# A change to a kernel

A Trainium2 kernel in raw Bass. Each change is traced through the code before it is run; then its result is given, and at the end why.

## The inputs

From the reference program:

~~~python
D_MODEL = 1024
BATCH = 1
SEQ = 256
DEPTH = 2
GRID_W = 64
CTX_LEN = 256
CONV_CH = 256
CONV_WIDTH = 31
NAT_HEADS = 4
NAT_HEAD_DIM = 64
NAT_W = NAT_HEADS * NAT_HEAD_DIM
NAT_KH = 8
NAT_KW = 16
FNET_GROUPS = 4
FNET_GROUP_DIM = 64
FNET_W = FNET_GROUPS * FNET_GROUP_DIM
GQA_Q_HEADS = 8
GQA_KV_HEADS = 2
GQA_HEAD_DIM = 64
GQA_Q_W = GQA_Q_HEADS * GQA_HEAD_DIM
GQA_KV_W = GQA_KV_HEADS * GQA_HEAD_DIM
GQA_WINDOW = 128
GQA_BLOCK = 128
ROPE_BASE = 10000.0
PEER_HEADS = 8
PEER_N_KEYS = 128
PEER_N_EXPERTS = PEER_N_KEYS * PEER_N_KEYS
PEER_TOPK = 16
PEER_D_KEY = 256
PEER_CHUNK = 128
N_BRANCH = 4
LN_EPS = 1e-5
NEG_INF = -1e30
DEEPNORM_ALPHA = (2 * DEPTH) ** 0.25
DEEPNORM_BETA = (8 * DEPTH) ** -0.25
IN_SIZES = (2 * CONV_CH, NAT_W, NAT_W, NAT_W, FNET_W, GQA_Q_W, GQA_KV_W, GQA_KV_W, N_BRANCH * D_MODEL)
IN_TOTAL = sum(IN_SIZES)
kernel_name = "hybrid_parallel_branch_peer_diffusion_block"
_drawn_inputs = setup_inputs
def setup_inputs(seed: int = 0) -> dict:
    key = jax.random.key(seed)
    ks = jax.random.split(key, 28)
    f32 = jnp.float32
    D = D_MODEL
    L = DEPTH
    def nrm(k, shape, s):
        return jax.random.normal(k, shape, f32) * s
    return {
        "x": nrm(ks[0], (BATCH, SEQ, D), 1.0),
        "c": nrm(ks[1], (BATCH, D), 1.0),
        "ctx": nrm(ks[2], (BATCH, CTX_LEN, D), 1.0),
        "c_ctx": nrm(ks[3], (D,), 1.0),
        "w_ada": nrm(ks[4], (L, D, 6 * D), D ** -0.5),
        "b_ada": nrm(ks[5], (L, 6 * D), 0.01),
        "w_in": nrm(ks[6], (L, D, IN_TOTAL), D ** -0.5),
        "b_in": nrm(ks[7], (L, IN_TOTAL), 0.01),
        "conv_w": nrm(ks[8], (L, CONV_WIDTH, CONV_CH), CONV_WIDTH ** -0.5),
        "conv_b": nrm(ks[9], (L, CONV_CH), 0.01),
        "conv_ln_g": 1.0 + nrm(ks[10], (L, CONV_CH), 0.1),
        "conv_ln_b": nrm(ks[11], (L, CONV_CH), 0.01),
        "nat_rpb": nrm(ks[12], (L, NAT_HEADS, 2 * NAT_KH - 1, 2 * NAT_KW - 1), 0.1),
        "gqa_sink": nrm(ks[13], (L, GQA_Q_HEADS), 1.0),
        "w_branch_a": nrm(ks[14], (L, CONV_CH, D), CONV_CH ** -0.5),
        "w_branch_b": nrm(ks[15], (L, NAT_W, D), NAT_W ** -0.5),
        "w_branch_c": nrm(ks[16], (L, FNET_W, D), FNET_W ** -0.5),
        "w_branch_d": nrm(ks[17], (L, GQA_Q_W, D), GQA_Q_W ** -0.5),
        "w_out": nrm(ks[18], (L, D, D), D ** -0.5 * DEEPNORM_BETA),
        "ln1_g": 1.0 + nrm(ks[19], (L, D), 0.1),
        "ln1_b": nrm(ks[20], (L, D), 0.01),
        "peer_wq": nrm(ks[21], (L, D, PEER_HEADS * PEER_D_KEY), D ** -0.5),
        "peer_k1": nrm(ks[22], (L, PEER_HEADS, PEER_N_KEYS, PEER_D_KEY // 2), (PEER_D_KEY // 2) ** -0.5),
        "peer_k2": nrm(ks[23], (L, PEER_HEADS, PEER_N_KEYS, PEER_D_KEY // 2), (PEER_D_KEY // 2) ** -0.5),
        "peer_u": nrm(ks[24], (L, PEER_N_EXPERTS, D), D ** -0.5),
        "peer_v": nrm(ks[25], (L, PEER_N_EXPERTS, D), DEEPNORM_BETA),
        "ln2_g": 1.0 + nrm(ks[26], (L, D), 0.1),
        "ln2_b": nrm(ks[27], (L, D), 0.01),
    }
def setup_inputs(seed=0):
    import zlib
    import numpy as np
    out = dict(_drawn_inputs(seed))
    spreads = {}
    factors = {'b_in': 4.754,
     'conv_b': 16.24,
     'conv_ln_b': 22.208,
     'nat_rpb': 5.342,
     'gqa_sink': 8.0,
     'ln2_b': 2.857}
    for name, (base, spread) in spreads.items():
        noise = np.random.default_rng([zlib.crc32(name.encode()), seed]).standard_normal(out[name].shape)
        drawn = base * np.exp(spread * noise) if base else spread * noise
        out[name] = __import__('jax').numpy.asarray(drawn.astype(out[name].dtype))
    for name, factor in factors.items():
        out[name] = (out[name] * factor).astype(out[name].dtype)
    return out
~~~

## The kernel

This version passes the check below. Parts that the changes do not touch are left out, as marked.

~~~python
import concourse.bass as bass
from concourse import mybir
from contextlib import ExitStack
F32 = mybir.dt.float32
BF16 = mybir.dt.bfloat16
U32 = mybir.dt.uint32
ALU = mybir.AluOpType
ACT = mybir.ActivationFunctionType
AX = mybir.AxisListType.X
D = 1024
P = 128
TOK = 256
TT = TOK // P
KD = D // P
# ... lines 15 to 24 left out
HEADS, TOPK, NKEY = 8, 16, 128
# ... lines 26 to 32 left out
C_NV, C_GQ, C_GK, C_GV, C_GATE = 8, 12, 16, 17, 18
# ... lines 34 to 41 left out
TILE = 2 * D
# ... lines 43 to 51 left out
    def __init__(self, layer, stream, units, own, tiles=tuple(range(TT)), weights=None):
        self.l, self.s, self.units, self.own, self.tiles, self.weights = layer, stream, units, own, tiles, weights
# ... lines 54 to 57 left out
        self.l, self.s, self.f, self.front, self.early, self.apart = layer, stream, f, front, early, apart
# ... lines 59 to 80 left out
SCRIPT = [("ada", 0, 0, 4), ("norm", KV0), ("ada", 0, 4, 8), ("norm", FL0), ("front", KV0), ("front", FL0),
          ("back", BL0),
          ("norm", FC0), ("front", FC0), ("back", BC0),
          ("after", 0, 0, SLACK), ("residual", LAT0, 0), ("after", 0, 1, SLACK), ("residual", LAT0, 1),
          ("norm", FL1), ("front", FL1), ("early", BL1),
          ("after", 1, 0, SLACK), ("residual", CTX0, 0), ("norm", KV1A), ("front", KV1A),
          ("after", 1, 1, 0), ("residual", CTX0, 1),
          ("norm", KV1B), ("front", KV1B), ("back", BL1),
          ("after", 2, 0, SLACK), ("residual", LAT1, 0), ("after", 2, 1, 0), ("residual", LAT1, 1)]
SHARE = {"ada": 1.0, "ln": 1.5, "unit": 0.9, "fft": 0.9, "rope": 1.2, "job": 2.0, "conv": 1.3, "gate": 1.1, "out": 0.9,
         "sum": 1.5, "rows": 2.5, "wq": 0.95, "sel": 2.5, "res": 2.0,
# ... lines 92 to 94 left out
class Weave:
# ... lines 96 to 100 left out
    def run(self, parts, experts, tile_ready=None):
        credit = 0.0
        for what, *args in SCRIPT:
# ... lines 104 to 121 left out
            if what == "residual":
# ... lines 123 to 126 left out
    def add(self, ins):
        self.n += 1
        ins.then_inc(self.sem, 1)
        return ins
    def wait(self):
        self.eng.wait_ge(self.sem, self.n)
    def link(self, ins):
        self.add(ins)
        self.wait()
def attention_jobs():
    return [(br, c, qt) for br, pairs in ((0, NAT_H // 2), (1, GQA_H // 2)) for c in range(pairs) for qt in range(TT)]
JOBS = attention_jobs()
NORM_COUNTS = dict(stat=1, std=1, xn=TT)
TURN_COUNTS = dict(xnT=TT, u_ready=TT)
LN_COUNTS = {**NORM_COUNTS, **TURN_COUNTS}
CONV_COUNTS = dict(conv_done=1, cmean=1, csq=1, cvar=1, cstd=1, cnorm=1, ya=1)
# ... lines 143 to 153 stand in the diff
    if r.own:
        n["unit"] += 6
        n["unit_act"] += 6
        if r.s == 0:
            n.update(ropemm=1, roped=1)
    return n
def build(nc, x, ctx, ccols, cols_c, w_ada, w_rows, w_in, w_gate, w_out, w_q, w_key, b_in, nat_bias, gqa_sink, peer_uv0, peer_uv1,
          ident_c, wave_c, band_c, iota_c, strip_c, out):
    es = ExitStack()
    with es:
# ... lines 164 to 167 left out
        def part(of, at, shape, dt=F32):
# ... lines 169 to 182 left out
        scratch = sb("scratch", [P, TT, D])
        W = sb("W", [P, NW, SLOT])
        X = sb("X", [P, 2, TT, D])
# ... lines 186 to 196 left out
        ident = sb("ident", [P, P])
# ... lines 198 to 208 left out
        gT = sb("gT", [P, 2, TOK])
        eT = sb("eT", [P, 2, TOK], U32)
# ... lines 211 to 218 left out
        mv = sb("mv", [P, TT, 2])
        sd = sb("sd", [P, TT])
# ... lines 221 to 234 left out
        scr = scratch[:, :, :].rearrange("p t d -> p (t d)")
# ... lines 236 to 256 left out
        isel_a = part(mix, 2 * TILE - 2 * HEADS * TOPK, [2, HEADS * TOPK])
# ... lines 258 to 271 left out
        ts = part(small, 1024, [HEADS, TOPK])
# ... lines 273 to 279 left out
        PS = es.enter_context(nc.psum_tensor("PS", [P, 8 * 512], F32))
        kept_gates = nc.dram_tensor("kept_gates", [KD, P, KEPT * TOK], F32, kind="Internal").ap()
        xrows = nc.dram_tensor("xrows", [3, TT, 2, GRP, NR, 3, D // 2], BF16, kind="Internal").ap()
        def bank(i, a=0, b=512):
            return PS[:, i * 512 + a:i * 512 + b]
        def two(i):
            return PS[:, i * 512:(i + 2) * 512]
# ... lines 287 to 320 left out
            def at(self, n, v):
                return v + self.base.get(n, 0)
        at_of = {}
# ... lines 324 to 361 left out
        def y_of(f, tt):
            return ysb[:, :] if tt == 0 else scratch[:, 1, :] if f == CTX0 else y_second
# ... lines 364 to 374 left out
        def _(sp):
# ... lines 376 to 400 left out
            def ada(l, lo, hi):
                for i in range(lo, hi):
                    wtile(ada_p, i + 1, w_ada[i])
                    if l == 0 and i == 2:
                        sp.dma_start(X[:, 1], ctx[0].rearrange("(t p) d -> p t d", p=P)).then_inc(x_land[1], 16)
                    if l == 0 and i == 7:
                        layer_rows(0)
                        sp.dma_start(X[:, 0], x[0].rearrange("(t p) d -> p t d", p=P)).then_inc(x_land[0], 16)
# ... lines 409 to 439 left out
            def back(b):
# ... lines 441 to 459 left out
                    wtile(a["wo"], a.at("wo", 2 * t + 2), w_out[l, t])
# ... lines 461 to 468 left out
                for t in range(8):
                    wtile(a["wo"], a.at("wo", KD + 2 * t + 2), w_q[l, t])
                    if t == 2:
                        sp.wait_ge(a["xnT"], a.at("xnT", TT))
                        sp.dma_start(scr, w_key[l]).then_inc(a["kT_land"], 16)
            def early(b):
                a, before = at_of["early", b], at_of["back", BC0]
                sp.wait_ge(before["sel_s"], before.at("sel_s", 2 * TT))
# ... lines 477 to 480 left out
            def residual(f, tt):
                if f == LAT1:
                    a = at_of["residual", f]
                    sp.wait_ge(a["x_new"], a.at("x_new", tt + 1))
                    sp.dma_start(out[0, tt * P:(tt + 1) * P], X[:, 0, tt, :]).then_inc(out_s, 16)
# ... lines 486 to 493 left out
        def _(pool):
# ... lines 495 to 531 left out
            def front(r):
                for tt in r.tiles:
                    yield "ln"
                if r.own:
                    taps[r] = convolve(r)
                for n in range(len(r.units)):
                    for half in range(2):
                        yield "unit"
                        if r.own and n >= 5:
                            next(taps[r], None)
                if r is FL1:
                    yield "sel"
                    yield TILE_READY
                if r.own:
# ... lines 546 to 567 left out
            def back(b):
# ... lines 569 to 582 left out
                if b.apart:
# ... lines 584 to 586 left out
                    for q in range(8):
                        yield "sel"
# ... lines 589 to 600 left out
                for q in range(8):
                    yield "sel"
                yield TILE_READY
            def residual(f, tt):
                for q in range(3):
                    yield "res"
            weave = woven["pool"] = Weave()
            asked = [0]
            def ask(n):
                q, n = n // TOK, n % TOK
                f = ORDER[q]
# ... lines 612 to 618 stand in the diff
                if whole >= SLOTS:
                    pool.wait_ge(weighed, (whole - SLOTS) // GRP + 1)
                if b.apart and n < SLOTS:
                    pool.wait_ge(a["wo"], a.at("wo", KD + 16 + 2 * n + 2))
                t = token(n // GRP, n % GRP)
                slot, _ = slot_of(q, n)
                pool.indirect_dma_start(ring[:, slot, :], None, (peer_uv0, peer_uv1)[b.l],
                                        bass.IndirectOffsetOnAxis(eT[:, f % 2, t:t + 1], 0)).then_inc(expert_land[slot], 16)
# ... lines 627 to 634 left out
            weave.run(dict(ada=ada, norm=norm, front=front, early=early, back=back, residual=residual), experts(), ask_ahead)
        @block.tensor
        def _(pe):
# ... lines 638 to 670 left out
            def transposes(a, normed, tiles=tuple(range(TT))):
                for n, tt in enumerate(tiles):
                    pe.wait_ge(normed["xn"], normed.at("xn", n + 1))
                    for k in range(KD):
                        last = T.transpose(bank(2 + 2 * tt + k // 4, (k % 4) * P, (k % 4 + 1) * P),
                                           scratch[:, tt, k * P:(k + 1) * P], ident[:, :])
                    last.then_inc(a["xnT"], 1)
                    yield "ln"
            def row(at, col):
                for k in range(KD):
                    last = T.matmul(bank(at + k // 4, (k % 4) * P, (k % 4 + 1) * P),
                                    col[:, k:k + 1].to_broadcast([P, P]), ident[:, :], start=True, stop=True)
                return last
            front_slots = {}
            def front(r):
                a = at_of["front", r]
# ... lines 687 to 689 left out
                yield from transposes(a, at_of["norm", r], r.tiles)
# ... lines 691 to 721 left out
                if r is FL1:
                    b = at_of["back", BC0]
                    pe.wait_ge(b["sel"], b.at("sel", TT))
                    T.transpose(bank(5, 0, P), isel_s[:, 0, :], ident[:, :])
                    T.transpose(bank(5, P, 2 * P), ts[:, :, :].rearrange("p h k -> p (h k)"), ident[:, :])\
                        .then_inc(b["selT"], 1)
                    pe.wait_ge(b["sel_s"], b.at("sel_s", 2 * TT))
# ... lines 729 to 830 left out
            def turned(at, src):
                for k in range(KD):
                    last = T.transpose(bank(at + k // 4, (k % 4) * P, (k % 4 + 1) * P), src(k), ident[:, :])
                return last
            def apart(b, a):
# ... lines 836 to 838 left out
                row(4, cols[:, l, R_L1:R_L1 + KD]).then_inc(a["rowp"], 1)
                row(6, cols[:, l, R_L1 + KD:R_L1 + 2 * KD]).then_inc(a["rowp"], 1)
                pe.wait_ge(a["xn"], a.at("xn", 1))
                turned(2, lambda k: scratch[:, 0, k * P:(k + 1) * P]).then_inc(a["xnT"], 1)
# ... lines 843 to 845 left out
                keys = part(W[:, arrived(), :], 0, [SEG, NKEY])
                def unit(tt, u):
# ... lines 848 to 850 left out
                    if n >= 2:
                        pe.wait_ge(a["wo_s"], a.at("wo_s", KD + n - 1))
# ... lines 853 to 856 left out
                    last.then_inc(a["wo"], 1)
                def scores(tt, c):
                    n = 4 * tt + c
                    pe.wait_ge(a["wo_s"], a.at("wo_s", KD + 16 * tt + 4 * c + 4))
                    if n == 0:
                        pe.wait_ge(a["x_mid"], a.at("x_mid", TT))
# ... lines 863 to 868 left out
                for u in range(16):
# ... lines 870 to 872 left out
                    if u == 6:
                        pe.wait_ge(a["xn"], a.at("xn", TT))
                        pe.wait_ge(a["xread"], a.at("xread", 1))
                        turned(0, lambda k: scratch[:, 1, k * P:(k + 1) * P]).then_inc(a["xnT"], 1)
                for u in range(16):
                    unit(1, u)
                    if u == 0:
# ... lines 880 to 891 stand in the diff
                    yield "late"
                pe.wait_ge(a["sc_s"], a.at("sc_s", 8))
                for q in range(8):
                    if q == 7:
                        pe.wait_ge(a["sel"], a.at("sel", TT))
                        T.transpose(bank(5, 0, P), isel[:, 0, :], ident[:, :])
                        T.transpose(bank(5, P, 2 * P), ts[:, :, :].rearrange("p h k -> p (h k)"), ident[:, :])\
                            .then_inc(a["selT"], 1)
                        pe.wait_ge(a["sel_s"], a.at("sel_s", 2 * TT))
                    yield "sel"
# ... lines 902 to 904 left out
            def back(b):
                a, l, s = at_of["back", b], b.l, b.s
# ... lines 907 to 969 left out
                for n in range(KD):
                    if n % 2 == 0:
                        slot = arrived()
                    if n >= 4:
                        pe.wait_ge(a["wo_s"], a.at("wo_s", n - 3))
# ... lines 975 to 979 left out
                    last.then_inc(a["wo"], 1)
                    yield "out"
                pe.wait_ge(a["wo_s"], a.at("wo_s", KD))
# ... lines 983 to 991 left out
                for q in range(2):
                    pe.wait_ge(a["rsum"], a.at("rsum", q + 1))
                    row(2 + 2 * q, cols[:, l, R_L1 + q * KD:R_L1 + (q + 1) * KD]).then_inc(a["rowp"], 1)
                yield "sum"
                yield "sum"
                pe.wait_ge(a["x_mid"], a.at("x_mid", TT))
# ... lines 998 to 1005 left out
                for u in range(21):
                    if u < 16:
# ... lines 1008 to 1011 left out
                        if u >= 2:
                            pe.wait_ge(a["wo_s"], a.at("wo_s", KD + u - 1))
# ... lines 1014 to 1019 left out
                        last.then_inc(a["wo"], 1)
                    else:
                        yield "wq"
                    if u >= 4 and (u % 4 == 1 and u < 16 or u == 16):
                        c = (u - 1) // 4 - 1 if u < 16 else 3
                        pe.wait_ge(a["wo_s"], a.at("wo_s", KD + 4 * c + 4))
                        if c == 0:
                            pe.wait_ge(a["kT_land"], a.at("kT_land", 16))
# ... lines 1028 to 1037 left out
                for q in range(8):
                    if q == 7:
                        pe.wait_ge(a["sel"], a.at("sel", 1))
                        T.transpose(bank(4, 0, P), isel[:, 0, :], ident[:, :])
                        T.transpose(bank(4, P, 2 * P), ts[:, :, :].rearrange("p h k -> p (h k)"), ident[:, :])\
                            .then_inc(a["selT"], 1)
                        pe.wait_ge(a["sel_s"], a.at("sel_s", 2))
                    yield "sel"
                yield TILE_READY
            def residual(f, tt):
                a = at_of["residual", f]
                l, s = OF[f].l, OF[f].s
                r0, r1, r2 = row_banks(f, tt)
# ... lines 1051 to 1054 left out
                row(r1, cols[:, l, R_L2:R_L2 + KD]).then_inc(a["rows2"], 1)
                yield "res"
                pe.wait_ge(a["y_mixed"], a.at("y_mixed", tt + 1))
                if r2 == r1:
                    pe.wait_ge(a["y_scaled"], a.at("y_scaled", tt + 1))
                row(r2, cols[:, l, R_L2 + KD:R_L2 + 2 * KD]).then_inc(a["rows2"], 1)
                pe.wait_ge(a["x_new"], a.at("x_new", tt + 1))
                yield "res"
            def experts():
                for q, f in enumerate(ORDER):
# ... lines 1065 to 1079 left out
                    for n in range(TOK):
                        g, k = n // GRP, n % GRP
                        whole = q * TOK + n
                        if n == 0:
                            pe.wait_ge(a["sel_s"], a.at("sel_s", 2))
# ... lines 1085 to 1111 left out
        def _(act):
            A = nc.scalar.activation
            act.wait_ge(first, 16 * 4)
            act.wait_ge(set_up, 7)
            A(silu_c[:, :, 0:2], cc[:, :, :], ACT.Silu).then_inc(silu_s, 1)
            for s_ in range(2):
                act.wait_ge(crow_p, s_ + 1)
                A(crow[:, s_, :], two(6 * s_), ACT.Copy).then_inc(crow_s, 1)
            def ada_copy(l, i, pb):
# ... lines 1121 to 1123 left out
                A(stage_c[:, i % 2, :], bank(pb, 0, 2 * P), ACT.Copy).then_inc(ada_c, 1)
# ... lines 1125 to 1133 left out
            def spread(a, n, tiles, t0=0):
                act.wait_ge(a["stat"], a.at("stat", n + 1))
                A(sd[:, t0:t0 + tiles], mv[:, t0:t0 + tiles, 1:2].rearrange("p t a -> p (t a)"), ACT.Sqrt, bias=eps[:, 0:1])\
                    .then_inc(a["std"], 1)
# ... lines 1138 to 1150 left out
            def front(r):
# ... lines 1152 to 1179 left out
                for q in range(4):
                    act.wait_ge(a["unit"], a.at("unit", nu + q + 1))
                    A(fs[:, q // 2, q % 2, :], bank(2 + q, 0, TOK), ACT.Copy).then_inc(a["unit_act"], 1)
                    if q % 2:
                        yield "fft"
                for q in range(2):
                    act.wait_ge(a["unit"], a.at("unit", nu + 4 + q + 1))
                    A(yb[:, 4 + q, :], bank(2 + q, 0, TOK), ACT.Copy).then_inc(a["unit_act"], 1)
# ... lines 1188 to 1191 left out
            def conv(a, l):
                yield "conv"
                act.wait_ge(a["cvar"], a.at("cvar", 1))
                A(hstd[:, :], bank(2, TOK, 2 * TOK), ACT.Sqrt, bias=eps[:, 0:1]).then_inc(a["cstd"], 1)
                act.wait_ge(a["cnorm"], a.at("cnorm", 1))
                for q in range(2):
                    last = A(yb[:, q, :], hacc[:, q, :], ACT.Silu, scale=cols[:, l, R_CG + q:R_CG + q + 1],
# ... lines 1199 to 1201 left out
            def gates(a, l):
                for j in range(KD):
                    for g in range(NB):
# ... lines 1205 to 1209 left out
                        A(sg[:, n % 2, :], bank(2 + n % 4, 0, TOK), ACT.Tanh, scale=0.5,
                          bias=cols[:, l, C_GATE + g * KD + j:C_GATE + g * KD + j + 1]).then_inc(a["sig"], 1)
                        yield "gate"
            def early(b):
                a, l = at_of["early", b], b.l
                yield from conv(a, l)
                for n in range(4 * KD):
# ... lines 1217 to 1227 left out
                    A(to, bank(2 + n % 4, 0, TOK), ACT.Tanh, scale=0.5,
# ... lines 1229 to 1238 left out
            def apart(b, a):
# ... lines 1240 to 1245 left out
                def unit(tt, u):
                    n = 16 * tt + u
                    act.wait_ge(a["wo"], a.at("wo", KD + n + 1))
                    A(qT[:, u // 4 % 2, u % 4, tt * P:(tt + 1) * P], bank(2 + u % 2, 0, P), ACT.Copy).then_inc(a["wo_s"], 1)
                def scores(tt, c):
# ... lines 1251 to 1254 left out
                    A(to, bank(4 + c % 2), ACT.Copy).then_inc(a["sc_s"], 1)
# ... lines 1256 to 1258 left out
                spread(a, 0, 1, 0)
                spread(a, 1, 1, 0)
                spread(a, 2, 1, 1)
                act.wait_ge(mod_s, mod_count(l, 1))
                modulate_tile(0)
                spread(a, 3, 1, 1)
# ... lines 1265 to 1270 left out
                    if u == 12:
                        rows_out(0)
                for u in range(16):
                    unit(1, u)
                    if u == 0:
# ... lines 1276 to 1283 stand in the diff
                for q in range(8):
                    if q == 7:
                        chosen(b, a, 1, 5)
                    yield "sel"
                yield TILE_READY
                rows_out(1)
                yield "rows"
            def stored(b, a, tt):
                to, last = xrows[b.f, tt], (GRP - 1) * NR
# ... lines 1293 to 1301 stand in the diff
            def back(b):
                a, l, s = at_of["back", b], b.l, b.s
                w = 2 * TOK if s == 0 else TOK
                def exps(n):
                    br, c, qt = JOBS[n]
                    q, ex = n % 3, exp_of(s, n)
                    act.wait_ge(a["sm"], a.at("sm", n + 1))
                    for e in range(2):
                        last = A(ex[:, e, :], ex[:, e, :], ACT.Exp, bias=st[:, q, 4 + e:5 + e],
                                 accum_out=st[:, q, 6 + e:7 + e])
                    if br:
                        last = A(st[:, q, 8:10], st[:, q, 8:10], ACT.Exp)
                    last.then_inc(a["exp"], 1)
                def probs(n):
# ... lines 1316 to 1318 left out
                    if s == 0:
                        A(PT[:, 0:w], bank(4), ACT.Copy)
                        A(PT[:, w:2 * w], bank(0), ACT.Copy).then_inc(a["pts"], 1)
                    else:
                        A(PT[:, 0:2 * w], bank(4), ACT.Copy).then_inc(a["pts"], 1)
                def outputs(n):
                    br, c, qt = JOBS[n]
                    act.wait_ge(a["O"], a.at("O", n + 1))
                    A(yb[:, (2, 6)[br] + c, qt * P:(qt + 1) * P], bank(5, 0, P), ACT.Copy).then_inc(a["y"], 1)
# ... lines 1328 to 1342 left out
                for n in range(KD):
                    yield "out"
                    act.wait_ge(a["wo"], a.at("wo", n + 1))
                    A(oT[:, n, :], bank(2 + n % 4, 0, TOK), ACT.Copy, scale=mod[:, l, s, 16 + n:17 + n])\
                        .then_inc(a["wo_s"], 1)
                    yield "out"
                if b.apart:
                    yield from apart(b, a)
                    return
                for q in range(4):
                    if q == 2:
                        spread(a, 0, TT)
# ... lines 1355 to 1358 left out
                for u in range(21):
                    yield "wq"
                    if u < 16:
                        act.wait_ge(a["wo"], a.at("wo", KD + u + 1))
                        A(qT[:, u // 4 % 2, u % 4, :], bank(2 + u % 2, 0, TOK), ACT.Copy).then_inc(a["wo_s"], 1)
# ... lines 1364 to 1367 left out
                    if u >= 4 and (u % 4 == 1 and u < 16 or u == 16):
# ... lines 1369 to 1371 left out
                        for tt in range(TT):
                            act.wait_ge(a["sc_ps"], a.at("sc_ps", 2 * c + tt + 1))
                            A(segs[:, c % 2, tt, :], bank(4 + tt), ACT.Copy).then_inc(a["sc_s"], 1)
                    yield "wq"
                for q in range(8):
                    if q == 7:
                        chosen(b, a, 0, 4)
                    yield "sel"
                yield TILE_READY
            def residual(f, tt):
                a = at_of["residual", f]
# ... lines 1383 to 1386 left out
            def experts():
                for q, f in enumerate(ORDER):
# ... lines 1389 to 1396 left out
                    for n in range(TOK):
# ... lines 1398 to 1403 left out
                        if k == GRP - 1:
                            act.wait_ge(summed, q * NG + g + 1)
                            A(ge[:, g % 2, :], hdot[:, g % 2, :], ACT.Gelu).then_inc(gelu_s, 1)
                            if g + 2 < NG:
                                x_rows(g + 2)
                            if g % NR == NR - 1:
                                tt = g // NR
                                act.wait_ge(weighed, q * NG + g + 1)
                                if q:
                                    r = at_of["residual", ORDER[q - 1]]
                                    act.wait_ge(r["x_new"], r.at("x_new", tt + 1))
# ... lines 1415 to 1417 left out
                                A(y_of(f, tt), two(6), ACT.Copy).then_inc(y_out, 1)
# ... lines 1419 to 1422 left out
        def _(dve):
# ... lines 1424 to 1436 left out
            def spread(a, n, tiles, t0=0):
                dve.wait_ge(a["std"], a.at("std", n + 1))
                ch.link(V.reciprocal(sd[:, t0:t0 + tiles], sd[:, t0:t0 + tiles]))
            def normalised(dst, src, t):
                return V.tensor_scalar(dst, src, mv[:, t, 0:1], sd[:, t:t + 1], ALU.subtract, ALU.mult)
            def normed_rows(a, s, turn, tiles=tuple(range(TT))):
                stats([X[:, s, tt, :] for tt in tiles], a["stat"], tiles[0])
                spread(a, turn, len(tiles), tiles[0])
                for tt in tiles:
# ... lines 1446 to 1448 left out
                    normalised(scratch[:, tt, :], X[:, s, tt, :], tt).then_inc(a["xn"], 1)
# ... lines 1450 to 1562 left out
            def conv(a):
# ... lines 1564 to 1566 left out
                V.tensor_tensor(hsq[:, :, :], hacc[:, :, :], hacc[:, :, :], ALU.mult).then_inc(a["csq"], 1)
# ... lines 1568 to 1570 left out
                V.tensor_tensor(hacc[:, :, :], hacc[:, :, :], hstd[:, :].unsqueeze(1).to_broadcast([P, 2, TOK]),
                                ALU.mult).then_inc(a["cnorm"], 1)
# ... lines 1573 to 1619 left out
            def merge(a):
                for j in range(KD):
                    kept = W[:, merge_slot[j], 0:KEPT * TOK].rearrange("p (g t) -> p g t", g=KEPT)
                    for m in range(2):
# ... lines 1624 to 1626 left out
                        V.scalar_tensor_tensor(to, kept[:, 1 + m, :], 1.0, bank(2 + n % 4, TOK, 2 * TOK), ALU.add, ALU.mult)\
# ... lines 1628 to 1635 left out
            def back(b):
                a, l, s = at_of["back", b], b.l, b.s
# ... lines 1638 to 1641 left out
                def bounded(n):
# ... lines 1643 to 1659 left out
                    if br:
                        of_c = sink[:, c:GQA_H:GQA_H // 2]
                        ch.link(V.tensor_tensor(st[:, q, 2:4], st[:, q, 2:4], of_c, ALU.max))
                        ch.link(V.tensor_scalar(st[:, q, 4:6], st[:, q, 2:4], -1.0, None, ALU.mult))
                        V.tensor_tensor(st[:, q, 8:10], of_c, st[:, q, 4:6], ALU.add).then_inc(a["sm"], 1)
                    else:
                        V.tensor_scalar(st[:, q, 4:6], st[:, q, 2:4], -1.0, None, ALU.mult).then_inc(a["sm"], 1)
                def normed(n):
# ... lines 1668 to 1675 left out
                    for e in range(2):
                        last = V.tensor_scalar(stage_c[:, d, e * P:(e + 1) * P], ident[:, :], st[:, q, 10 + e:11 + e], None,
                                               ALU.mult)
# ... lines 1679 to 1701 left out
                if b.apart:
                    yield from apart(b, a)
                    return
                for tt in range(TT):
                    dve.wait_ge(a["resT"], a.at("resT", tt + 1))
                    V.scalar_tensor_tensor(scratch[:, tt, :], X[:, s, tt, :], ALPHA, two(2 + 2 * tt), ALU.mult, ALU.add)\
                        .then_inc(a["rsum"], 1)
# ... lines 1709 to 1721 stand in the diff
                for tt in range(TT):
                    rows_ = two(2 + 2 * tt)
                    dve.wait_ge(a["urow"], a.at("urow", tt + 1))
                    ch.link(V.tensor_copy(xs[:, tt, 0, :], rows_))
                    V.tensor_tensor(xtmp, rows_, xs[:, tt, 0, :], ALU.subtract).then_inc(a["xread"], 1)
                    dve.wait_ge(a["xread"], a.at("xread", tt + 1))
                    ch.link(V.tensor_copy(xs[:, tt, 1, :], xtmp))
                    ch.link(V.tensor_tensor(xtmp, xtmp, xs[:, tt, 1, :], ALU.subtract))
# ... lines 1730 to 1732 left out
                for u in range(21):
                    yield "wq"
                    if u >= 5:
# ... lines 1736 to 1738 left out
                        top16([(v16[:, tt * SEG + g, :], i16[:, tt * SEG + g, :],
                                segs[:, c % 2, tt, (g % 4) * NKEY:(g % 4 + 1) * NKEY], rest[:, tt, :]) for tt in range(TT)])
# ... lines 1741 to 1745 left out
            def second_selection():
                a, f = at_of["back", BC0], at_of["front", FL1]
                dve.wait_ge(f["xnT"], f.at("xnT", TT))
                dve.wait_ge(a["selT"], a.at("selT", 1))
                candidates(1, 0, HEADS, cand_s)
                for q in range(4):
                    top16([(ts[:, g, :], pos[:, g, :], cand_s[:, g, :], cand_rest_s[:, g % 2, :]) for g in (2 * q, 2 * q + 1)])
# ... lines 1753 to 1760 left out
                joined(isel_s)
            def selection(a, tt, index):
                candidates(tt, 0, HEADS, cand)
                for q in range(4):
                    top16([(ts[:, g, :], pos[:, g, :], cand[:, g, :], cand_rest[:, g, :]) for g in (2 * q, 2 * q + 1)])
                    yield "sel"
                bounded_pairs(a)
                decoded(0, HEADS, dec)
                yield "sel"
                for e in range(2):
                    picked(tt, 0, HEADS, e, hot, index)
                    if e == 0:
                        yield "sel"
                joined(index)
                yield "sel"
                weighted(a, tt)
                yield "sel"
# ... lines 1778 to 1788 left out
            def decoded(h0, nh, dec):
# ... lines 1790 to 1794 left out
                ch.add(V.tensor_scalar(dec[:, 1, :], dec[:, 0, :], float(PAIR_C), -float(PAIR_C), ALU.max, ALU.add))
                ch.add(V.tensor_copy(dec[:, 2, :], ab[:, 1, m0:m1]))
                ch.link(V.tensor_scalar(dec[:, 3, :], dec[:, 0, :], 8.0, 8.0, ALU.is_ge, ALU.mult))
                ch.add(V.tensor_single_scalar(ab[:, 0, m0:m1], ab[:, 0, m0:m1], 3, ALU.logical_shift_right))
                ch.add(V.scalar_tensor_tensor(dec[:, 4, :], dec[:, 0, :], float(PAIR_C), dec[:, 2, :],
                                              ALU.is_lt, ALU.mult))
                ch.link(V.scalar_tensor_tensor(dec[:, 5, :], dec[:, 0, :], float(PAIR_B), dec[:, 3, :],
                                               ALU.is_lt, ALU.mult))
                ch.add(V.tensor_tensor(abf[:, 0, m0:m1], ab[:, 0, m0:m1], dec[:, 1, :], ALU.add))
                ch.link(V.tensor_tensor(abf[:, 1, m0:m1], dec[:, 4, :], dec[:, 5, :], ALU.add))
            def picked(tt, h0, nh, e, hot, index):
# ... lines 1806 to 1811 left out
                ch.link(V.tensor_tensor(one4, one4, iv[:, :, e, :].unsqueeze(2).to_broadcast([P, nh, TOPK, TOPK]), ALU.mult))
                ch.link(V.reduce_sum(index[:, e, m0:m1], one, AX))
            def joined(index):
                ch.link(V.scalar_tensor_tensor(index[:, 0, :], index[:, 0, :], float(NKEY), index[:, 1, :],
                                               ALU.mult, ALU.add))
            def bounded_pairs(a):
                ch.link(V.tensor_copy(hsum[:, 0, :], ts[:, :, 0:1].rearrange("p h k -> p (h k)")))
                V.tensor_tensor(ts[:, :, :], ts[:, :, :], hsum[:, 0, :].unsqueeze(2).to_broadcast([P, HEADS, TOPK]),
                                ALU.subtract).then_inc(a["tsub"], 1)
            def weighted(a, tt):
                dve.wait_ge(a["texp"], a.at("texp", tt + 1))
                ch.link(V.reduce_sum(hsum[:, 1, :], ts[:, :, :], AX))
                ch.link(V.reciprocal(hsum[:, 1, :], hsum[:, 1, :]))
                V.tensor_tensor(ts[:, :, :], ts[:, :, :], hsum[:, 1, :].unsqueeze(2).to_broadcast([P, HEADS, TOPK]),
                                ALU.mult).then_inc(a["sel"], 1)
            def apart(b, a):
                s = b.s
                def summed_row(tt):
                    dve.wait_ge(a["resT"], a.at("resT", tt + 1))
# ... lines 1831 to 1842 stand in the diff
                    spread(a, 2 * tt + 1, 1, tt)
                    normalised(scratch[:, tt, :], X[:, s, tt, :], tt).then_inc(a["xn"], 1)
                def split(tt):
                    rows_, spare = (two(2), xtmp) if tt else (two(0), scratch[:, 0, :])
                    dve.wait_ge(a["urow"], a.at("urow", tt + 1))
                    ch.link(V.tensor_copy(xs[:, tt, 0, :], rows_))
                    V.tensor_tensor(spare, rows_, xs[:, tt, 0, :], ALU.subtract).then_inc(a["xread"], 1)
                    dve.wait_ge(a["xread"], a.at("xread", tt + 1))
                    ch.link(V.tensor_copy(xs[:, tt, 1, :], spare))
                    ch.link(V.tensor_tensor(spare, spare, xs[:, tt, 1, :], ALU.subtract))
# ... lines 1853 to 1856 left out
                stats([scratch[:, 0, :]], a["stat"], 0)
# ... lines 1858 to 1860 left out
                stats([scratch[:, 1, :]], a["stat"], 1)
# ... lines 1862 to 1867 left out
                for c in range(4):
                    dve.wait_ge(a["sc_s"], a.at("sc_s", c + 1))
                    for g in (4 * c, 4 * c + 2):
                        top16([(v16[:, g + e, :], i16[:, g + e, :], segs_a[:, c % 2, (g % 4 + e) * NKEY:(g % 4 + e + 1) * NKEY],
                                rest_a[:, e, :]) for e in range(2)])
                    dve.sem_inc(a["top"], 1)
                    candidates(0, 2 * c, 2, cand_a[:, 2 * c:2 * c + 2, :])
                    top16([(ts[:, h, :], pos[:, h, :], cand_a[:, h, :], cand_rest_a[:, h % 2, :]) for h in (2 * c, 2 * c + 1)])
                bounded_pairs(a)
                ch.link(V.tensor_copy(i16f[:, 0:SEG, :], i16[:, 0:SEG, :]))
                decoded(0, HEADS, dec_a)
# ... lines 1879 to 1885 stand in the diff
                    if q % 2 == 0:
                        dve.wait_ge(a["sc_s"], a.at("sc_s", 4 + q // 2 + 1))
                    top16([(v16[:, SEG + 2 * q + e, :], i16[:, SEG + 2 * q + e, :], segs_b[:, 2 * q + e, :], rest_a[:, e, :])
                           for e in range(2)])
                    yield "late"
                dve.wait_ge(a["selT"], a.at("selT", 1))
# ... lines 1892 to 1895 left out
            def residual(f, tt):
                a = at_of["residual", f]
                l, s = OF[f].l, OF[f].s
                q = ORDER.index(f)
                dve.wait_ge(y_out, 2 * q + tt + 1)
                dve.wait_ge(a["rows2"], a.at("rows2", 3 * tt + 1))
                r0, r1, r2 = row_banks(f, tt)
                ch.link(V.tensor_tensor(y_of(f, tt), y_of(f, tt), two(r0), ALU.mult))
                V.scalar_tensor_tensor(y_of(f, tt), X[:, s, tt, :], ALPHA, y_of(f, tt), ALU.mult, ALU.add)\
                    .then_inc(a["y_mixed"], 1)
# ... lines 1906 to 1919 stand in the diff
                for q, f in enumerate(ORDER):
                    for n in range(TOK):
                        g, k = n // GRP, n % GRP
                        slot, landed = slot_of(q, n)
                        dve.wait_ge(expert_land[slot], landed)
                        for h in range(2):
                            u_half = ring[:, slot, h * 512:(h + 1) * 512]
                            dve.wait_ge(xb_s, 2 * (q * TOK + n) + h + 1)
                            V.tensor_tensor_reduce(out=u_half, in0=u_half, in1=bank(x_bank(q, n) + h), scale=1.0, scalar=0.0,
                                                   op0=ALU.mult, op1=ALU.add, accum_out=hcol[:, g % 2, k, h:h + 1])\
                                .then_inc(dotted, 1)
                        if k == GRP - 1:
# ... lines 1932 to 1937 left out
                            V.tensor_tensor(zcol[:, g % 2, :, NR - 1:NR].rearrange("p k a -> p (k a)"), ge[:, g % 2, :],
                                            gT[:, f % 2, at:at + (GRP - 1) * NR + 1:NR], ALU.mult).then_inc(w_s, 1)
# ... lines 1940 to 1942 left out
            for l in range(DEPTH):
                ch.add(V.tensor_scalar(qcols[:, l, 0:2], cols[:, l, 4:6], SCALE, None, ALU.mult))
                ch.add(V.tensor_scalar(qcols[:, l, 2:6], cols[:, l, R_GQ:R_GQ + 4], SCALE, None, ALU.mult))
                ch.add(V.tensor_scalar(cols[:, l, C_GATE:R_ADA], cols[:, l, C_GATE:R_ADA], 0.5, None, ALU.mult))
            ch.wait()
            woven["dve"] = Weave()
            woven["dve"].run(dict(ada=ada, norm=norm, front=front, early=early, back=back, residual=residual), experts())
# ... lines 1950 to 1956 left out
    both = np.stack([np.cos(w), np.sin(w)])
# ... lines 1958 to 1989 left out
def laid_out(inputs):
# ... lines 1991 to 2004 left out
    for l in range(DEPTH):
# ... lines 2006 to 2008 left out
        own = np.concatenate([w[:, 0:C_GQ * P], gq, w[:, C_GK * P:C_GATE * P]], axis=1)
# ... lines 2010 to 2034 left out
    both = np.concatenate([inputs["c"], inputs["c_ctx"][None]], axis=0)
# ... lines 2036 to 2054 left out
~~~

## The check

Each version is built for the chip and then run in the instruction-level simulator with its race detector on. The run must end, and the outputs must be finite and agree with the reference within bounds. A version can fail by a data race, a semaphore race, a deadlock, NaN or inf, wrong values, a read of memory that it has not written, or a refusal by the build. The simulator fills memory that was never written with NaN and refuses most reads of bytes that still belong to an earlier tile.

## Change 1, to the kernel above

~~~diff
--- before.py
+++ after.py
@@ -143,11 +143,11 @@
 EARLY_COUNTS = dict(CONV_COUNTS, gate=32, sig=32, half=2 * KD, part=KD)
 BACK_COUNTS = dict(S=12, sm=12, exp=12, pn=12, ptp=12, pts=12, O=12, y=12, gate=32, merged=32, macc=KD, wo=24, wo_s=24, resT=TT, rsum=TT, rowp=2,
                    x_mid=TT, urow=TT, xread=TT, xsplit=TT, xs0=48, xs1=48, kT_land=16, sc_ps=8, sc_s=8, top=4, tsub=TT,
-                   texp=TT, sel=TT, selT=TT, sel_s=2 * TT, **{**LN_COUNTS, "stat": 2, "std": 2})
+                   texp=TT, sel=TT, selT=TT, sel_s=2 * TT, idx=0, idxT=0, **{**LN_COUNTS, "stat": 2, "std": 2})
 RES_COUNTS = dict(stat=1, std=1, rows2=3, y_mixed=1, y_scaled=1, x_new=1)
 def back_counts(b):
     n = {**BACK_COUNTS, "gate": 16, "merged": 16} if b.early else {**BACK_COUNTS, **CONV_COUNTS, "sig": 32}
-    return {**n, "wo": KD + 32, "wo_s": KD + 32, "stat": 4, "std": 4, "kT_land": 0} if b.apart else n
+    return {**n, "wo": KD + 32, "wo_s": KD + 32, "stat": 4, "std": 4, "kT_land": 0, "idx": 1, "idxT": 1} if b.apart else n
 def front_counts(r):
     act = sum(u[0] in "TQ" for u in r.units)
     n = dict(xnT=r.nt, u_ready=r.nt, unit=len(r.units), unit_act=act, unit_dve=len(r.units) - act)
@@ -612,7 +612,7 @@
                 b = OF[f]
                 a = at_of["back", b]
                 if n % P == 0:
-                    pool.wait_ge(a["sel_s"], a.at("sel_s", 2 * (n // P) + 2))
+                    pool.wait_ge(a["sel_s"], a.at("sel_s", 2 * (n // P) + 1))
                 whole = q * TOK + n
                 if whole == 0:
                     pool.wait_ge(row_done, len(ROW_TILES))
@@ -880,12 +880,13 @@
                         scores(0, 3)
                     if u and u % 4 == 0:
                         scores(1, u // 4 - 1)
+                pe.wait_ge(a["idx"], a.at("idx", 1))
+                T.transpose(bank(6, 0, P), isel_a[:, 0, :], ident[:, :]).then_inc(a["idxT"], 1)
                 scores(1, 3)
                 pe.wait_ge(a["u_ready"], a.at("u_ready", TT))
                 pe.wait_ge(a["wo_s"], a.at("wo_s", KD + 32))
                 turned(2, lambda k: uT[:, k, P:TOK]).then_inc(a["urow"], 1)
                 pe.wait_ge(a["sel"], a.at("sel", 1))
-                T.transpose(bank(6, 0, P), isel_a[:, 0, :], ident[:, :])
                 T.transpose(bank(6, P, 2 * P), ts[:, :, :].rearrange("p h k -> p (h k)"), ident[:, :]).then_inc(a["selT"], 1)
                 yield TILE_READY
                 for q in range(LATE):
@@ -1276,8 +1277,13 @@
                         scores(0, 3)
                     if u and u % 4 == 0:
                         scores(1, u // 4 - 1)
+                    if u == 8:
+                        exponents(a, 0)
+                act.wait_ge(a["idxT"], a.at("idxT", 1))
+                A(eT[:, b.f % 2, 0:P], bank(6, 0, P), ACT.Copy).then_inc(a["sel_s"], 1)
                 scores(1, 3)
-                chosen(b, a, 0, 6)
+                act.wait_ge(a["selT"], a.at("selT", 1))
+                A(gT[:, b.f % 2, 0:P], bank(6, P, 2 * P), ACT.Copy).then_inc(a["sel_s"], 1)
                 yield TILE_READY
                 for q in range(LATE):
                     yield "late"
@@ -1293,9 +1299,11 @@
                 act.dma_start(to[0].rearrange("k r q d -> (k r) q d"), xs[:, tt, :, 0:D // 2]).then_inc(a[f"xs{tt}"], 16)
                 act.dma_start(to[1, 1:GRP].rearrange("k r q d -> (k r) q d"), xs[0:last, tt, :, D // 2:D]).then_inc(a[f"xs{tt}"], 16)
                 act.dma_start(to[1, 0], xs[last:P, tt, :, D // 2:D]).then_inc(a[f"xs{tt}"], 16)
-            def chosen(b, a, tt, at):
+            def exponents(a, tt):
                 act.wait_ge(a["tsub"], a.at("tsub", tt + 1))
                 A(ts[:, :, :], ts[:, :, :], ACT.Exp).then_inc(a["texp"], 1)
+            def chosen(b, a, tt, at):
+                exponents(a, tt)
                 act.wait_ge(a["selT"], a.at("selT", tt + 1))
                 A(eT[:, b.f % 2, tt * P:(tt + 1) * P], bank(at, 0, P), ACT.Copy).then_inc(a["sel_s"], 1)
                 A(gT[:, b.f % 2, tt * P:(tt + 1) * P], bank(at, P, 2 * P), ACT.Copy).then_inc(a["sel_s"], 1)
@@ -1709,13 +1717,14 @@
                     yield "sum"
                 dve.wait_ge(a["rsum"], a.at("rsum", TT))
                 stats([scratch[:, tt, :] for tt in range(TT)], a["stat"])
+                dve.wait_ge(a["stat"], a.at("stat", 1))
                 spread(a, 0, TT)
                 for tt in range(TT):
-                    ch.link(normalised(scratch[:, tt, :], scratch[:, tt, :], tt))
                     dve.wait_ge(a["rowp"], a.at("rowp", 1))
-                    ch.link(V.tensor_tensor(scratch[:, tt, :], scratch[:, tt, :], two(2), ALU.mult))
+                    ch.link(V.scalar_tensor_tensor(scratch[:, tt, :], scratch[:, tt, :], mv[:, tt, 0:1], two(2), ALU.subtract, ALU.mult))
                     dve.wait_ge(a["rowp"], a.at("rowp", 2))
-                    V.tensor_tensor(X[:, s, tt, :], scratch[:, tt, :], two(4), ALU.add).then_inc(a["x_mid"], 1)
+                    V.scalar_tensor_tensor(X[:, s, tt, :], scratch[:, tt, :], sd[:, tt:tt + 1], two(4), ALU.mult, ALU.add)\
+                        .then_inc(a["x_mid"], 1)
                     dve.wait_ge(a["x_mid"], a.at("x_mid", tt + 1))
                     yield "sum"
                 yield from normed_rows(a, s, 1)
@@ -1831,12 +1840,13 @@
                     V.scalar_tensor_tensor(scratch[:, tt, :], X[:, s, tt, :], ALPHA, two(2 - 2 * tt), ALU.mult, ALU.add)\
                         .then_inc(a["rsum"], 1)
                 def middle(tt):
+                    dve.wait_ge(a["rowp"], a.at("rowp", 1))
+                    dve.wait_ge(a["stat"], a.at("stat", 2 * tt + 1))
+                    ch.add(V.scalar_tensor_tensor(scratch[:, tt, :], scratch[:, tt, :], mv[:, tt, 0:1], two(4), ALU.subtract, ALU.mult))
                     spread(a, 2 * tt, 1, tt)
-                    ch.link(normalised(scratch[:, tt, :], scratch[:, tt, :], tt))
-                    dve.wait_ge(a["rowp"], a.at("rowp", 1))
-                    ch.link(V.tensor_tensor(scratch[:, tt, :], scratch[:, tt, :], two(4), ALU.mult))
                     dve.wait_ge(a["rowp"], a.at("rowp", 2))
-                    V.tensor_tensor(X[:, s, tt, :], scratch[:, tt, :], two(6), ALU.add).then_inc(a["x_mid"], 1)
+                    V.scalar_tensor_tensor(X[:, s, tt, :], scratch[:, tt, :], sd[:, tt:tt + 1], two(6), ALU.mult, ALU.add)\
+                        .then_inc(a["x_mid"], 1)
                     dve.wait_ge(a["x_mid"], a.at("x_mid", tt + 1))
                     stats([X[:, s, tt, :]], a["stat"], tt)
                 def normed(tt):
@@ -1879,7 +1889,8 @@
                 for h0 in (0, HEADS // 2):
                     for e in range(2):
                         picked(0, h0, HEADS // 2, e, hot_a, isel_a)
-                joined(isel_a)
+                V.scalar_tensor_tensor(isel_a[:, 0, :], isel_a[:, 0, :], float(NKEY), isel_a[:, 1, :], ALU.mult, ALU.add)\
+                    .then_inc(a["idx"], 1)
                 weighted(a, 0)
                 yield TILE_READY
                 for q in range(LATE):
@@ -1906,14 +1917,15 @@
                 dve.wait_ge(a["y_mixed"], a.at("y_mixed", tt + 1))
                 yield "res"
                 stats([y_of(f, tt)], a["stat"])
-                spread(at_of["residual", f, tt], 0, 1)
-                ch.link(normalised(y_of(f, tt), y_of(f, tt), 0))
                 yield "res"
+                own = at_of["residual", f, tt]
+                dve.wait_ge(a["stat"], own.at("stat", 1))
                 dve.wait_ge(a["rows2"], a.at("rows2", 3 * tt + 2))
-                V.tensor_tensor(y_of(f, tt), y_of(f, tt), two(r1), ALU.mult).then_inc(a["y_scaled"], 1)
+                V.scalar_tensor_tensor(y_of(f, tt), y_of(f, tt), mv[:, 0, 0:1], two(r1), ALU.subtract, ALU.mult).then_inc(a["y_scaled"], 1)
+                spread(own, 0, 1)
                 dve.wait_ge(a["y_scaled"], a.at("y_scaled", tt + 1))
                 dve.wait_ge(a["rows2"], a.at("rows2", 3 * tt + 3))
-                V.tensor_tensor(X[:, s, tt, :], y_of(f, tt), two(r2), ALU.add).then_inc(a["x_new"], 1)
+                V.scalar_tensor_tensor(X[:, s, tt, :], y_of(f, tt), sd[:, 0:1], two(r2), ALU.mult, ALU.add).then_inc(a["x_new"], 1)
                 dve.wait_ge(a["x_new"], a.at("x_new", tt + 1))
                 yield "res"
             def experts():
~~~

### Trace

1. The diff, hunk by hunk.
 - Counts: new semaphores `idx` and `idxT`, 0 by default and 1 for `b.apart`.
 - Pool: the `sel_s` wait before gathers drops from 2·(n//P)+2 to +1, so it is 1 for tile 0 and 3 for tile 1.
 - PE `apart`: the transpose of `isel_a` into bank 6 [0,P) moves ahead of `scores(1, 3)`, after a wait on `idx`. The transpose of `ts` into bank 6 [P,2P) stays after `sel`.
 - ACT `apart`: `exponents(a, 0)` at u == 8; the eT copy after `idxT`; the gT copy after `selT`. `chosen` is split.
 - DVE `back`, `middle` and `residual`: subtract-and-scale with a row, then scale-and-add, use `mv`, `sd`, `two(2)`/`two(4)`/`two(6)`/`two(r1)`/`two(r2)`.
 - DVE `apart`: the join into `isel_a` increments `idx`.

2. DVE `middle(tt)`: does `mv` hold its value before the new read? `stats([scratch[:, 0, :]], a["stat"], 0)` gives stat 1, the stats of X inside `middle(0)` give 2, those of scratch 1 give 3, and those of X again give 4. The wait is `2 * tt + 1`, so 1 and 3, matching. `ch.add` on the first product is followed by `ch.link(V.reciprocal(...))` inside `spread`, and that link waits for the chain's full count, product included. The second operation then reads finished scratch and `sd`. ACT's Sqrt and the product both only read `mv`. The algebra is (x−mean)·g·rstd+b, as before. Each operation has one tensor input in PSUM, which VectorE allows.

3. DVE `back`, non-apart: the stat wait of 1 precedes `spread(a, 0, TT)`, whose link waits on the reciprocal. In the loop the product is linked and the add reads `sd[:, tt:tt + 1]`. `x_mid` increments once per tile, as before. This closes.

4. `residual`: could the two bases disagree? The stat wait uses `own.at("stat", 1)`, and `spread(own, 0, 1)` uses the same base as the removed line. The product increments `y_scaled`, and the add waits `a.at("y_scaled", tt + 1)`. PE with `r2 == r1` waits on `y_scaled` before rewriting the banks, and the product has read `two(r1)` by then. `spread` waits on ACT's Sqrt, which needs only stat. No cycle appears.

5. ACT at u == 8 waits `tsub` 1: can that hang? DVE reaches `bounded_pairs` after `sc_s` 4 at most, and `scores(0, 3)` on ACT precedes u == 8 in the loop text. The printed DVE lines between wait only on `sc_s`. PE's `idx` wait follows the unit loop, and DVE needs nothing later from PE to reach it. `weighted` needs `texp` 1, already given at u == 8. No deadlock.

6. Does Exp on `ts` meet a DVE access? Between `bounded_pairs` and `weighted`, DVE's printed work touches `i16f`, `dec_a`, `hot_a` and `isel_a`. `weighted` waits `texp`. This closes on printed lines.

7. Pool at `sel_s` ≥ 1: the ACT order is eT copy, then gT copy, both in one strict FIFO (the Trainium skill's queue rule for ScalarE), so value 1 means tile 0's eT. For tile 1, `chosen` writes eT first, so 3 means eT. The ACT lines for BC0's second tile are left out. Ring slots: n = 0 waits wo KD+18, n = 7 waits KD+32, which are the last uses of the `w_q` tiles. That gate is unchanged.

8. gT was formerly covered by the gather's wait. Who orders DVE's `gT` read now? PE's `pe.wait_ge(a["sel_s"], a.at("sel_s", 2))` at n == 0 precedes its experts' work, and DVE waits `xb_s` before each dot; the producer lines of `xb_s` are left out. For tile 1, PE waits `2 * TT` before `TILE_READY`. On the printed lines this closes.

9. `isel_a`: DVE writes row 0 and increments `idx`; PE waits `idx` 1. Later DVE waits `selT` 1, which PE increments after both transposes in program order. Reuse is covered.

10. Bank 6 in `apart`. Writers after `row(6, ...)`: PE's first transpose (columns 0 to 127), then PE's second (columns 128 to 255). Reader between them: ACT `A(eT[:, b.f % 2, 0:P], bank(6, 0, P), ACT.Copy)`, after `idxT`. Does anything make PE's second transpose come after that read?
 - PE after `idxT`: `scores(1, 3)` waits wo_s KD+16+12+4 = KD+32, met by ACT's last unit, which is issued before the eT copy.
 - `u_ready` TT: tile 1's units already needed that data.
 - wo_s KD+32 again: the same earlier event.
 - `sel` 1: from DVE `weighted`, which waits `texp` 1, issued on ACT at u == 8, also before the eT copy.
 - `pe.wait_ge(a["sc_s"], a.at("sc_s", 8))` would be after the copy, but it stands below the second transpose.
 The left-out lines of `scores` could wait on `sc_s`, but ACT's eighth increment comes from `scores(1, 3)` itself, so at most 7 can be waited for there, and that precedes the eT copy in ACT's order.

11. What the old code did there: both transposes ran back to back after `sel`, and ACT read after `selT`, so PE and ACT were ordered on bank 6. The new split leaves a PE write and an ACT read of one bank, all four quadrants, with no semaphore between them. The columns differ, so bytes do not overlap. The Trainium skill's PSUM page says a TensorE write and a ScalarE read in one bank × quadrant collide even at disjoint columns, and that guarding must be by bank. In likely timing ACT copies during `scores(1, 3)` and the eight transposes of `turned`, so an actual overlap is improbable; the ordering is still absent.

12. Weighing. Arithmetic, semaphore counts and gather gating hold on the printed lines. The one fault found is the unordered bank 6 pair in `apart`. It is met if the race detector judges PSUM by bank and by ordering; if it judges by bytes or by simulated overlap, the version would go through. The forecast is a data race of the bank kind, held with moderate confidence.

Verdict before the run: it fails with a data race (chance of passing: 42 in 100).

### Result

The version failed with a data race.

~~~text
PsumBankConflict: PSUM bank conflict (core 0): PE WRITE(PS) and the earlier Activation READ(PS) both use PSUM bank 6, partitions 0-31, and nothing orders them: the earlier instruction is Activation instruction #242 and engine PE is only synchronized with Activation instructions through #241.
Prior Instruction I-13726 : ACT Activation wait:S[idxT]>=1 out=[dt.uint32@eT_set:[[512, 128], [1, 128]]] in=[dt.float32@PS_set+3072:[[4096, 128], [1, 128]], 0, 1, 0] func=ActivationFunctionType.Copy  update:S[sel_s]++1
Current Instruction I-5496 :  PE Matmult wait:S[sel]>=1 out=[dt.float32@PS_set+3200:[[4096, 128], [1, 128]]] in=[dt.float32@ident_set:[[128, 128], [1, 128]], dt.float32@small_set+1024:[[2048, 128], [1, 128]]] start_tensor_calc=True stop_tensor_calc=True is_transpose=True tile_size=(128, 128) tile_position=(0, 0)  update:S[selT]++1
~~~

## Trying a fix

Step 10 found this pair: the `Matmult` I-5496 writes `PS_set+3200`, and I-13726, Activation #242, reads `PS_set+3072`, while PE is synchronized only through #241. PE must wait for that copy's `sel_s` increment before the `ts` transpose.

~~~diff
--- before.py
+++ after.py
@@ -888,4 +888,5 @@
                 turned(2, lambda k: uT[:, k, P:TOK]).then_inc(a["urow"], 1)
                 pe.wait_ge(a["sel"], a.at("sel", 1))
+                pe.wait_ge(a["sel_s"], a.at("sel_s", 1))
                 T.transpose(bank(6, P, 2 * P), ts[:, :, :].rearrange("p h k -> p (h k)"), ident[:, :]).then_inc(a["selT"], 1)
                 yield TILE_READY
~~~

The first `sel_s` increment comes from the `eT` copy, so the wait puts the second write after that read. The copy needs only `idxT`, which PE has already given, so no cycle arises, and no count changes. The second increment follows `selT` and hence this wait. The remaining risk is a hidden fault: Pool now gathers before `scores(1, 3)`, whose keys lie in `W`, and the slot mapping is left out. Passing is likelier than not. Chance of passing: 77 in 100.

The patched version passed the check.

The run confirms that the new wait orders the second bank 6 write after the `eT` copy; the patched version was not run on a chip. This cures the fault, and the earlier `eT` copy and the lower gather wait stay. "PE must wait" holds while the `ts` transpose and the `eT` copy both use bank 6 and the copy does not wait for `selT`, and a wait on `sc_s` 8, which step 10 places after the copy, would serve as well as `sel_s`. "Pool now gathers before `scores(1, 3)`" should read may gather: `sel_s` at 1 permits it without forcing it. The slot mapping is left out, but these gathers write `ring` and the keys lie in `W`, so they spare the keys.

## Why change 1 failed

PSUM has to be guarded by bank and quadrant, not by bytes, so the disjoint columns do not separate the two accesses. The Trainium skill's PSUM page says a TensorE write and a ScalarE read overlapping in one bank and quadrant raise `PSUM_COLLISION`, even at disjoint columns, and that the reader mostly gets wrong data. A run on a chip would be harmed if the two overlapped; how often they would was not measured.

Before the change, ACT read only after `selT`, which followed both transposes.

The trace in hindsight. The forecast was right, and step 10 decided it: each of PE's waits between the two transposes can be met before the eT copy runs.

The doubt in step 12, whether the detector judges by bank or by bytes, is settled: by bank and partitions. "an actual overlap is improbable" in step 11 is a guess about timing, not run.

Steps 5 to 8 rested partly on left-out lines, among them the producer of `xb_s` and BC0's second tile. The patched version keeps the +1 gather wait, the split `sel_s` and the new arithmetic, so those doubts close for the check.

To carry over. When a change moves one of two writes to a PSUM bank earlier and gives it its own reader, check that some wait orders that read before or after the other write to the same bank and quadrant, even at disjoint columns.
